# A change to a kernel

A Trainium2 kernel in raw Bass. Each change is traced through the code before it is run; then its result is given, and at the end why.

## The inputs

From the reference program:

~~~python
D_MODEL = 2048
BATCH = 1
SEQ = 256
DEPTH = 1
MIX_WIDTH = D_MODEL
ATTN_WIDTH = MIX_WIDTH // 2
LRU_WIDTH = MIX_WIDTH - ATTN_WIDTH
HEAD_DIM = 64
N_Q_HEADS = ATTN_WIDTH // HEAD_DIM
N_KV_HEADS = 4
Q_PER_KV = N_Q_HEADS // N_KV_HEADS
WINDOW = 128
BLOCK = 128
ROPE_THETA = 10000.0
LRU_BLOCK = 64
N_LRU_BLOCKS = LRU_WIDTH // LRU_BLOCK
CONV_WIDTH = 4
CONV_PAD_LEFT = 2
CONV_PAD_RIGHT = CONV_WIDTH - 1 - CONV_PAD_LEFT
LRU_C = 8.0
PEER_HEADS = 8
PEER_QDIM = 256
PEER_HALF = PEER_QDIM // 2
N_KEYS = 128
N_EXPERTS = N_KEYS * N_KEYS
PEER_TOPK = 16
PEER_CHUNK = 128
EPS = 1e-6
NEG = -1e30
Q_COLS = N_Q_HEADS * HEAD_DIM
KV_COLS = N_KV_HEADS * HEAD_DIM
IN_COLS = Q_COLS + 2 * KV_COLS + 2 * LRU_WIDTH
DEPTH_2 = 2
N_A_LAYERS = DEPTH_2 // 2
N_B_LAYERS = DEPTH_2 - N_A_LAYERS
SSD_EXPAND = 2
SSD_D_INNER = SSD_EXPAND * D_MODEL
SSD_HEAD_DIM = 64
SSD_N_HEADS = SSD_D_INNER // SSD_HEAD_DIM
SSD_N_GROUPS = 8
SSD_HEADS_PER_GROUP = SSD_N_HEADS // SSD_N_GROUPS
def setup_inputs(seed=0):
    out = dict(first_inputs(seed))
    for name, value in second_inputs(seed + 1).items():
        if name != "x":
            out[name + "_2"] = value
    return out
def setup_inputs(seed=0):
    import zlib
    import numpy as np
    out = dict(_drawn_inputs(seed))
    spreads = {}
    factors = {'sink': 8.0,
     'fwd_ba': 8.0,
     'fwd_bx': 8.0,
     'bwd_ba': 8.0,
     'bwd_bx': 8.0,
     'g_attn_out': 4.927,
     'g_lru_out': 5.356,
     'g_ffn': 8.0,
     'ada_b_2': 6.647,
     'ln_g_2': 3.938,
     'ln_b_2': 4.016,
     'a_conv_b_2': 8.0,
     'a_D_2': 8.0,
     'a_norm_g_2': 8.0}
    for name, (base, spread) in spreads.items():
        noise = np.random.default_rng([zlib.crc32(name.encode()), seed]).standard_normal(out[name].shape)
        drawn = base * np.exp(spread * noise) if base else spread * noise
        out[name] = __import__('jax').numpy.asarray(drawn.astype(out[name].dtype))
    for name, factor in factors.items():
        out[name] = (out[name] * factor).astype(out[name].dtype)
    return out
~~~

## The kernel

This version passes the check below. Parts that the changes do not touch are left out, as marked.

~~~python
from contextlib import ExitStack
import numpy as np
import concourse.bass as bass
from concourse import mybir
ALU = mybir.AluOpType
ACT = mybir.ActivationFunctionType
AX = mybir.AxisListType
F32 = mybir.dt.float32
F32R = mybir.dt.float32r
BF16 = mybir.dt.bfloat16
U32 = mybir.dt.uint32
ds = bass.ds
P = 128
S = 256
# ... lines 15 to 21 left out
NQ, HD, NKV = 16, 64, 4
QC = NQ * HD
# ... lines 24 to 90 left out
        self.eng, self.sem, self.n = eng, sem, 0
# ... lines 92 to 98 left out
    def wait(self, back=0):
# ... lines 100 to 111 left out
def build(nc, a, out):
    ctx = ExitStack()
    with ctx:
# ... lines 115 to 119 left out
        def sem(name):
            if name not in names:
                names[name] = ctx.enter_context(nc.semaphore(name))
            return names[name]
        PS = psum("PS", [P, 8, 512])
# ... lines 125 to 163 left out
        sm = sb("sm", [P, 8, 3, 4], F32, mixer)
# ... lines 165 to 182 left out
        sinkb = sb("sinkb", [P, NQ], F32, mixer)
# ... lines 184 to 310 left out
        dve_link = sem("dve_link")
# ... lines 312 to 316 left out
        def rotate(eng, link, tt, src, heads, outs):
# ... lines 318 to 327 left out
            for o in outs:
                link.post(eng.tensor_tensor(o[:, :, 0:32], tmp[0], tmp[1], ALU.subtract))
                link(eng.tensor_tensor(o[:, :, 32:64], tmp[2], tmp[3], ALU.add))
        def rotate_queries(eng, link, tt):
            rotate(eng, link, tt, qn[:, tt, :], NQ, [qn[:, tt, :].rearrange("p (h d) -> p h d", d=HD)])
# ... lines 333 to 383 left out
        def _(pool):
# ... lines 385 to 388 left out
            pool.dma_start(sinkb[:, :], a["sink"].partition_broadcast(P)).then_inc(sem("window_loaded"), 16)
# ... lines 390 to 393 left out
            def low(body, u):
                pool.wait_ge(hi_done, 4 * body + u + 1)
                pool.tensor_tensor(w_lo[:, u, :], raw[:, u, :], w_hi[:, u, :].bitcast(F32), ALU.subtract)\
# ... lines 397 to 464 left out
        def _(pe):
# ... lines 466 to 563 left out
            pe.wait_ge(sem("bd_loaded"), 128)
            def gate_unit(n):
                kind, pair = GATE_UNITS[n]
                pe.wait_ge(dve_free, 2 + DVE_BLOCKS["rec"] + 2 * pair + 2)
                if n >= 2:
                    pe.wait_ge(sem("unit_read"), n - 1)
                for c in range(2):
                    last = pe.matmul(PS[:, 6 + n % 2, c * S:c * S + S], wbd[:, kind, 2 * pair + c, :],
                                     convT[:, 2 * pair + c, :], start=True, stop=True)
                last.then_inc(sem("unit_done"), 1)
            def gate_units(tile):
                if tile < 8:
                    gate_unit(2 * tile)
                    gate_unit(2 * tile + 1)
            token_columns(0, FIRST_BODY["q"], 2, 1, after=gate_units)
            token_columns(0, FIRST_BODY["kv"], 0, 2)
            steps = [(tt, g) for tt in range(TT) for g in range(NKV)]
            def gate_half(s):
                b, h = divmod(s, 2)
                if h == 0 and b < 2:
                    pe.wait_ge(sem("q_out"), 2)
                elif h == 0:
                    pe.wait_ge(act_free, ACT_BLOCKS["gate"] + b + 1)
                pe.wait_ge(lo_done, 4 * FIRST_BODY["gate"] + s + 1)
                for k in range(8):
                    w = slice(k * P, k * P + P)
                    last = three(PS[:, 2 + b % 2, 0:S], w_hi[:, s % 4, w], w_lo[:, s % 4, w],
                                 xt_hi[:, 8 * h + k, :], xt_lo[:, 8 * h + k, :], h == 0 and k == 0, h == 1 and k == 7)
                last.then_inc(tile_used, 1)
            def turn_heads():
                pe.wait_ge(sem("q_out"), 2)
                pe.wait_ge(sem("unit_read"), 16)
                pe.wait_ge(sem("rope_done"), 1)
                for tt in range(TT):
                    for c in range(QC // P):
                        pe.transpose(PS[:, 4 + c // 2, (c % 2) * S + tt * P:(c % 2) * S + tt * P + P],
                                     qn[:, tt, c * P:c * P + P], ident)
                    for g in range(NKV):
                        last = pe.transpose(PS[:, g // 2, (g % 2) * S + tt * P:(g % 2) * S + tt * P + P],
                                            kdup[:, tt, g, :, :].rearrange("p a d -> p (a d)"), ident)
                last.then_inc(sem("qk_turned"), 1)
            def scores(n):
                tt, g = steps[n]
                if n:
                    pe.wait_ge(sem("scores_read"), n)
                else:
                    pe.wait_ge(sem("qkT_done"), 2)
                for i in range(2):
                    for par in range(2):
                        h = slice(64 * par, 64 * par + 64)
                        last = pe.matmul(PS[:, par, i * S:i * S + S],
                                         qT[h, 2 * g + i, tt * P:tt * P + P], kT[h, g, :], start=True, stop=True)
                last.then_inc(sem("scores_done"), 1)
            def turn_probs(n):
                pe.wait_ge(sem("probs_done"), n + 1)
                if n:
                    pe.wait_ge(sem("pT_done"), n)
                for i in range(4):
                    for kc in range(2):
                        last = pe.transpose(PS[:, 4 + i // 2, ((i % 2) * 2 + kc) * P:((i % 2) * 2 + kc + 1) * P],
                                            pr[:, i, kc * P:kc * P + P], ident)
                last.then_inc(sem("p_turned"), 1)
            def values(n):
                tt, g = steps[n]
                pe.wait_ge(sem("pT_done"), n + 1)
                if n:
                    pe.wait_ge(sem("attn_out"), n)
                for i in range(4):
                    for kc in range(2):
                        last = pe.matmul(PS[:, 6, i * HD:i * HD + HD], pT[:, 2 * i + kc, :],
                                         kvn[:, kc, NKV * HD + g * HD:NKV * HD + g * HD + HD],
                                         start=kc == 0, stop=kc == 1, skip_group_check=True)
                last.then_inc(sem("pv_done"), 1)
            for s in range(16):
                gate_half(s)
                if s == 2:
                    turn_heads()
                if s in VALUES_AT:
                    values(VALUES_AT.index(s))
                if s in TURN_AT:
                    turn_probs(TURN_AT.index(s))
                if s in SCORES_AT:
                    scores(SCORES_AT.index(s))
            spare_products(16, 7)
            values(6)
            turn_probs(7)
            spare_products(8, 7)
            values(7)
            def recurrent_sum():
                pe.wait_ge(sem("y_low"), LC)
                pe.wait_ge(sem("lru_squared"), 1)
                for c in range(LC):
                    last = pe.matmul(PS[:, 7, 0:S], ones, rr[:, 1, c, :], start=c == 0, stop=c == LC - 1)
                last.then_inc(sem("lru_summed"), 1)
            def out_tile(t, rows=range(TT)):
                half, m = t // 16, t % 16
                pe.wait_ge(lo_done, 4 * FIRST_BODY["w_out"] + t + 1)
                if half == 0:
                    pe.wait_ge(sem("y_low"), m + 1)
                for tt in rows:
                    for g in range(2):
                        o = PS[:, 4 * half + 2 * tt + g, :]
                        t_, c = slice(tt * P, tt * P + P), slice(g * 512, g * 512 + 512)
                        pe.matmul(o, y_hi[:, m, t_], w_hi[:, t % 4, c], start=m == 0, stop=False,
                                  skip_group_check=True)
                        pe.matmul(o, y_lo[:, m, t_], w_hi[:, t % 4, c], start=False, stop=False,
                                  skip_group_check=True)
                        last = pe.matmul(o, y_hi[:, m, t_], w_lo[:, t % 4, c], start=False, stop=m == 15,
                                         skip_group_check=True)
                return last
            spare_products(22, 7)
            pe.wait_ge(sem("diag_done"), 2)
            for c in range(LC):
                for tt in range(TT):
                    last = pe.matmul(PS[:, 4 + c // 2, (c % 2) * S + tt * P:(c % 2) * S + tt * P + P],
                                     yn[:, tt, c * P:c * P + P], diag[:, tt, :], start=True, stop=True)
                if c % 2:
                    last.then_inc(sem("y_turned"), 1)
            pe.wait_ge(act_free, 2 + ACT_BLOCKS["gate"] + 8)
            pe.wait_ge(sem("scores_read"), 8)
            for t in range(30):
                if t == 16:
                    pe.wait_ge(sem("lru_root"), 1)
                out_tile(t).then_inc(tile_used, 1)
                if t == 4:
                    recurrent_sum()
            out_tile(30, (0,))
            out_tile(31, (0,)).then_inc(sem("first_rows"), 1)
            out_tile(30, (1,)).then_inc(tile_used, 1)
            out_tile(31, (1,)).then_inc(tile_used, 1)
            pe.wait_ge(sem("x_half"), 3)
            spare_products(28, 4)
            pe.wait_ge(sem("x1_done"), 1)
            pe.wait_ge(sem("diag_done"), 3)
            turn(1, lambda tt: diag[:, tt, :])
            turned_blocks("w_pq", act_free, ACT_BLOCKS["w_pq"], 1)
            pe.wait_ge(sem("keys_loaded"), 16)
            def score_keys(tt):
                if tt == 0:
                    pe.wait_ge(act_free, 2 + ACT_BLOCKS["w_pq"] + 16)
                else:
                    pe.wait_ge(sem("scores_out"), 1)
                for i in range(2 * PH):
                    last = pe.matmul(PS[:, 4 - 2 * tt + i // 4, (i % 4) * NK:(i % 4 + 1) * NK],
                                     pqT[:, i, tt * P:tt * P + P], skT[:, i, :], start=True, stop=True)
                last.then_inc(sem("keys_scored"), 1)
            def up_body(name, j):
                for b in range(2):
                    pe.wait_ge(act_free, 2 * j + (ACT_BLOCKS[name] + b + 1))
                    block_product(name, j, b, PS[:, b, 0:S])
            for b in range(2):
                pe.wait_ge(act_free, ACT_BLOCKS["up0"] + b + 1)
                block_product("up0", 0, b, PS[:, b, 0:S])
                score_keys(b)
            with pe.Fori(1, 12) as j:
                up_body("up0", j)
            pe.wait_ge(sem("slots_done"), 1)
            pe.wait_ge(sem("scores_out"), 2)
            for what in range(3):
                for tt in range(TT):
                    last = pe.transpose(PS[:, 2 + what, tt * P:tt * P + P],
                                        slots[:, what, tt * PH:(tt + 1) * PH, :].rearrange("p h k -> p (h k)"), ident)
            last.then_inc(sem("slots_turned"), 1)
            with pe.Fori(12, 16) as j:
                up_body("up0", j)
            pe.wait_ge(sem("route_over"), 2)
# ... lines 730 to 1071 left out
        def _(act):
# ... lines 1073 to 1184 left out
            def probs(n):
                act.wait_ge(sem("max_done"), n + 1)
                if n:
                    act.wait_ge(sem("p_turned"), n)
                act.activation(sm[:, n, 1, :], sm[:, n, 1, :], ACT.Exp).then_inc(sem("sink_exp"), 1)
                for i in range(4):
                    last = act.activation(pr[:, i, :], sc[:, i, :], ACT.Exp, bias=sm[:, n, 0, i:i + 1],
                                          accum_out=sm[:, n, 2, i:i + 1])
# ... lines 1193 to 1204 left out
            for s in range(16):
                gate_half(s)
                if s == 2:
                    act.wait_ge(sem("qk_turned"), 1)
                    act.activation(qT[:, :, :].rearrange("p c s -> p (c s)"),
                                   PS[:, 4:8, :].rearrange("p b n -> p (b n)"), ACT.Copy).then_inc(sem("qkT_done"), 1)
                    act.activation(kT[:, :, :].rearrange("p c s -> p (c s)"),
                                   PS[:, 0:2, :].rearrange("p b n -> p (b n)"), ACT.Copy).then_inc(sem("qkT_done"), 1)
# ... lines 1213 to 1508 left out
        def _(dve):
            link = Chain(dve, dve_link)
            def low(body, u):
                dve.wait_ge(hi_done, 4 * body + u + 1)
                dve.tensor_tensor(w_lo[:, u, :], raw[:, u, :], w_hi[:, u, :].bitcast(F32), ALU.subtract)\
# ... lines 1514 to 1527 left out
            def turned(n, scale, bias=None, ahead=None):
                if not bias:
                    for c in range(KC):
# ... lines 1531 to 1533 left out
                        dve.scalar_tensor_tensor(xt_lo[:, c, :], PS[:, c % 8, 0:S], scale(c),
                                                 xt_hi[:, c, :].bitcast(F32), ALU.mult, ALU.subtract)\
# ... lines 1536 to 1544 left out
                for c in range(KC):
# ... lines 1546 to 1548 left out
                    dve.tensor_tensor(xt_lo[:, c, :], xtmp[:, c % 2, :], xt_hi[:, c, :].bitcast(F32), ALU.subtract)\
                        .then_inc(xt_lo_done, 1)
            def balanced(n, scale, bias, ahead=None):
                for c in range(KC):
# ... lines 1553 to 1563 left out
                    dve.tensor_tensor(xt_lo[:, c, :], xtmp[:, c % 2, :], xt_hi[:, c, :].bitcast(F32), ALU.subtract)\
# ... lines 1565 to 1592 left out
                for t in range(4):
                    d = t - centre
                    if d < 0:
                        link(dve.scalar_tensor_tensor(o[:, -d:S], src[:, 0:S + d], weight(t), o[:, -d:S], ALU.mult, ALU.add))
                    if d > 0:
                        link(dve.scalar_tensor_tensor(o[:, 0:S - d], src[:, d:S], weight(t), o[:, 0:S - d], ALU.mult, ALU.add))
            dve.memset(stat[:, 11:12], 1.0).then_inc(sem("root_operand"), 1)
            dve.sem_inc(dve_free, 2)
            dve.wait_ge(consts_loaded, 16)
            dve.wait_ge(params_loaded, 16)
            row_norms(1)
            def first_low(c):
                if c % 4 == 3:
                    low(0, c // 4)
            turned(0, lambda c: pc[:, PC["g_mix"] + c:PC["g_mix"] + c + 1], ahead=first_low)
            lam = pc[:, PC["lam"]:PC["lam"] + 2 * LC]
            link(dve.tensor_scalar(spl[:, 0, :], lam, -1.0, None, ALU.mult))
            dve.scalar_tensor_tensor(spl[:, 1, :], lam, -1.0, lam, ALU.mult, ALU.min).then_inc(sem("lam_ready"), 1)
            dve.wait_ge(sem("lam_exp"), 1)
            softplus(spl[:, 5, :], spl[:, 0, :], spl[:, 1, :], spl[:, 2, :], spl[:, 3, :], spl[:, 4, :])
            link(dve.tensor_scalar(half_b[:, :], pc[:, PC["gate_b"]:PC["gate_b"] + 4 * LC], 0.5, None, ALU.mult))
            link(dve.tensor_scalar(spl[:, 6, :], spl[:, 5, :], 8.0, None, ALU.mult))
            dve.tensor_scalar(spl[:, 7, :], spl[:, 5, :], -8.0, None, ALU.mult).then_inc(sem("spl_done"), 1)
            def recurrent(i, b):
                convolve(one(convT, i), PS[:, b, 0:S], lambda t: pc[:, ds(4 * i + (PC["conv_w"] + t), 1)], 2)
                link(dve.tensor_scalar(one(convT, i), one(convT, i), pc[:, ds(i + PC["conv_b"], 1)], None, ALU.add))
                dve.sem_inc(dve_free, 1)
            recurrent.links = 5
            bodies("rec", recurrent)
            wide = lambda t: t.rearrange("p c s -> p (c s)")
            def inputs(dr):
                x = ii[:, dr, :, :]
                dve.wait_ge(sem("unit_read"), 12 + 4 * dr)
                link(dve.scalar_tensor_tensor(wide(x), wide(x), 1.0, wide(convT[:, :, :]), ALU.add, ALU.mult))
            def decay_squares(dr):
                dve.wait_ge(sem("decays_done"), dr + 1)
                if dr:
                    dve.wait_ge(sem("one_minus_done"), dr)
                link(dve.tensor_tensor(convT[:, :, :], aa[:, dr, :, :], aa[:, dr, :, :], ALU.mult))
            def one_minus(dr):
                dve.scalar_tensor_tensor(wide(rr[:, dr, :, :]), wide(convT[:, :, :]), 1.0, wide(rr[:, dr, :, :]),
                                         ALU.add, ALU.mult).then_inc(sem("one_minus_done"), 1)
                edge = 0 if dr == 0 else S - 1
                link(dve.memset(aa[:, dr, :, edge:edge + 1], 0.0))
            def drive(dr):
                x = ii[:, dr, :, :]
                dve.wait_ge(sem("root_done"), dr + 1)
                link(dve.scalar_tensor_tensor(wide(x), wide(x), 0.5, wide(rr[:, dr, :, :]), ALU.mult, ALU.mult))
            def scan(dr):
                a0, u0, o0 = wide(aa[:, dr, :, :]), wide(ii[:, dr, :, :]), wide(rr[:, dr, :, :])
                if dr:
                    a0, u0, o0 = a0[:, ::-1], u0[:, ::-1], o0[:, ::-1]
                link(dve.tensor_tensor_scan(o0, a0, u0, 0.0, ALU.mult, ALU.add))
            f = FIRST_BODY["q"] + 1
            q_work = {9: lambda: inputs(0), 10: lambda: inputs(1), 13: lambda: decay_squares(0), 14: lambda: one_minus(0)}
            for i in range(16):
                low(f + i // 4, i % 4)
                if i in q_work:
                    q_work[i]()
            f = FIRST_BODY["kv"] + 1
            dve.wait_ge(sem("window_loaded"), 32)
            def queries_rotated(tt):
                dve.wait_ge(sem("q_out"), tt + 1)
                rotate_queries(dve, link, tt)
            kv_work = {0: lambda: decay_squares(1), 1: lambda: one_minus(1), 2: lambda: queries_rotated(0),
                       4: lambda: queries_rotated(1)}
            def keys_rotated():
                dve.wait_ge(sem("kv_out"), 1)
                for tt in range(TT):
                    rotate_keys(dve, link, tt)
                dve.sem_inc(sem("rope_done"), 1)
            kv_work[6] = keys_rotated
            for i in range(8):
                low(f + i // 4, i % 4)
                if i in kv_work:
                    kv_work[i]()
            drive(0)
            steps = [(tt, g) for tt in range(TT) for g in range(NKV)]
            def maxima(n):
                tt, g = steps[n]
# ... lines 1673 to 1685 stand in the diff
                dve.wait_ge(sem("probs_done"), n + 1)
                link(dve.tensor_tensor(sm[:, n, 1, :], sm[:, n, 1, :], sm[:, n, 2, :], ALU.add))
                link(dve.reciprocal(sm[:, n, 1, :], sm[:, n, 1, :]))
                dve.wait_ge(sem("pv_done"), n + 1)
                o = yn[:, tt, g * S:(g + 1) * S].rearrange("p (i r d) -> p r i d", i=2, r=2)
                dve.tensor_tensor(o, PS[:, 6, 0:S].rearrange("p (r i d) -> p r i d", r=2, i=2),
                                  sm[:, n, 1, :].rearrange("p (r i) -> p r i", r=2).unsqueeze(3)
                                  .to_broadcast([P, 2, 2, HD]), ALU.mult).then_inc(sem("attn_out"), 1)
# ... lines 1694 to 1699 stand in the diff
                if s in SCORES_AT:
                    maxima(SCORES_AT.index(s))
                if s in gate_work:
                    gate_work[s]()
            head_rows(6)
            head_rows(7)
            row_norms(2)
            for c in range(LC):
                dve.wait_ge(sem("y_high"), 2 * (c // 2) + 2)
                dve.scalar_tensor_tensor(y_lo[:, c, :], PS[:, 4 + c // 2, (c % 2) * S:(c % 2) * S + S],
                                         pc[:, PC["g_attn"] + c:PC["g_attn"] + c + 1],
                                         y_hi[:, c, :].bitcast(F32), ALU.mult, ALU.subtract).then_inc(sem("y_low"), 1)
            dve.wait_ge(sem("gate_done"), 1)
            dve.tensor_tensor(convT[:, :, :], rr[:, 0, :, :], gateT[:, :, :], ALU.mult).then_inc(sem("y_mixed"), 1)
            def recurrent_scaled(c):
                dve.scalar_tensor_tensor(convT[:, c, :], convT[:, c, :], pc[:, PC["g_lru"] + c:PC["g_lru"] + c + 1],
                                         rstdb[:, 1, :], ALU.mult, ALU.mult).then_inc(sem("y_lru_done"), 1)
            def recurrent_low(c):
                dve.wait_ge(sem("y_high"), LC + c + 1)
                dve.tensor_tensor(y_lo[:, LC + c, :], convT[:, c, :], y_hi[:, LC + c, :].bitcast(F32), ALU.subtract)\
                    .then_inc(sem("y_low"), 1)
            def add_columns(tt, half):
                x = X[:, tt, half * TILE:half * TILE + TILE]
                dve.tensor_tensor(x, x, banks(4 * half + 2 * tt, 2), ALU.add).then_inc(sem("x_half"), 1)
            f = FIRST_BODY["w_out"] + 1
            dve.wait_ge(lo_done, 4 * f)
            for t in range(30):
                low(f + t // 4, t % 4)
                if t == 4:
                    dve.wait_ge(sem("lru_root"), 1)
                    link(dve.reciprocal(rstdb[:, 1, :], rstdb[:, 0, :]))
                    recurrent_scaled(0)
                    for c in range(LC):
                        if c + 1 < LC:
                            recurrent_scaled(c + 1)
                        recurrent_low(c)
                if t in (17, 18):
                    if t == 17:
                        dve.wait_ge(tile_used, 4 * FIRST_BODY["w_out"] + 16)
                    add_columns(t - 17, 0)
            dve.wait_ge(sem("first_rows"), 1)
            add_columns(0, 1)
            dve.wait_ge(tile_used, 4 * FIRST_BODY["w_out"] + 32)
            add_columns(1, 1)
            low(f + 7, 2)
            dve.wait_ge(sem("x_half"), 4)
            dve.sem_inc(sem("x1_done"), 1)
            dve.wait_ge(sem("x_squared"), 6)
            dve.tensor_tensor(stat[:, 0:2], stat[:, 0:2], stat[:, 14:16], ALU.add).then_inc(sem("sums_added"), 1)
            row_norms(3)
            def last_low(c):
                if c == 8:
                    low(f + 7, 3)
            turned(1, lambda c: pc[:, PC["g_ffn"] + c:PC["g_ffn"] + c + 1], ahead=last_low)
            bodies("w_pq")
            def best(values, left, o_values, o_indices, n):
                for i in range(n):
                    link.post(dve.max(o_values(i)[:, 0:8], values(i)))
                link.wait()
                for i in range(n):
                    link.post(dve.max_index(o_indices(i)[:, 0:8], o_values(i)[:, 0:8], values(i)))
                    link.post(dve.match_replace(left(i), o_values(i)[:, 0:8], values(i), -3.0e38))
                link.wait()
                for i in range(n):
                    link.post(dve.max(o_values(i)[:, 8:16], left(i)))
                link.wait()
                for i in range(n):
                    link.post(dve.max_index(o_indices(i)[:, 8:16], o_values(i)[:, 8:16], left(i)))
                link.wait()
            def best_keys(tt):
                k = 2 * PH * tt
                dve.wait_ge(sem("scores_out"), tt + 1)
                rest = cand[:, PH:2 * PH, :, :].rearrange("p g x y -> p (g x y)") if tt == 0 \
                    else pqT[:, 0:PH, :].rearrange("p c s -> p (c s)")
                best(lambda i: score[:, k + i, :], lambda i: rest[:, i * NK:i * NK + NK], lambda i: topv[:, k + i, :],
                     lambda i: topi[:, k + i, :], 2 * PH)
            for tt in range(TT):
                best_keys(tt)
            keyed = lambda t: t.rearrange("p (g h k) -> p g h k", h=2, k=TOPK)
            sixteen, topf, second = PS[:, 5, 0:TOPK], keyed(PS[:, 6, :]), keyed(PS[:, 7, :])
# ... lines 1780 to 1796 left out
            link(dve.tensor_tensor(selh[:, 0, :, :].bitcast(F32), pick[:, :, :],
                                   pick[:, :, 0:1].to_broadcast([P, G, TOPK]), ALU.subtract))
# ... lines 1799 to 1813 left out
            link(dve.tensor_tensor(rest, PS[:, 4, 0:S], slot_gate[:, 0, :], ALU.subtract))
            link(dve.tensor_copy(slot_gate[:, 1, :], rest))
            dve.tensor_tensor(slot_gate[:, 2, :], rest, slot_gate[:, 1, :], ALU.subtract)\
# ... lines 1817 to 1889 left out
            def stage_hid(quarter, chunk, seq, u):
                dve.wait_ge(stage_hi_done, seq + (CHUNKS[f"down{quarter}"] + 1))
                dve.tensor_tensor(st(st_lo, st2_lo, u), one(hid[quarter % 2], chunk), st(st_hi, st2_hi, u).bitcast(F32),
                                  ALU.subtract).then_inc(stage_lo_done, 1)
# ... lines 1894 to 1994 left out
            for half in range(2):
                k = slice(half * 8, half * 8 + 8)
                dve.tensor_tensor(w_dt_lo[:, k, :], w_dt[:, k, :], w_dt_hi[:, k, :].bitcast(F32), ALU.subtract)\
# ... lines 1998 to 2093 left out
            def chunk_low(c):
# ... lines 2095 to 2100 left out
                dve.tensor_tensor(o, xbc[:, c, :], y_h.bitcast(F32), ALU.subtract).then_inc(stage_lo_done, 1)
# ... lines 2102 to 2235 left out
            def shifted_low(c):
                dve.wait_ge(xt_hi_done, 4 * KC + c + 1)
                link.wait()
                dve.tensor_tensor(xt2_lo[:, c, :], xtmp[:, c % 2, :], xt2_hi[:, c, :].bitcast(F32), ALU.subtract)\
# ... lines 2240 to 2289 left out
            def head_low(h):
                dve.wait_ge(sem("o_high"), h + 1)
                dve.tensor_tensor(o_lo[:, h, :], PS[:, 7, S:2 * S], o_hi[:, h, :].bitcast(F32), ALU.subtract)\
# ... lines 2293 to 2357 left out
def lay_out(i):
# ... lines 2359 to 2402 left out
    o["sink"] = c(i["sink"][0].reshape(NKV, 2, 2).transpose(0, 2, 1)).reshape(NQ)
# ... lines 2404 to 2469 left out
~~~

## The check

Each version is built for the chip and then run in the instruction-level simulator with its race detector on. The run must end, and the outputs must be finite and agree with the reference within bounds. A version can fail by a data race, a semaphore race, a deadlock, NaN or inf, wrong values, a read of memory that it has not written, or a refusal by the build. The simulator fills memory that was never written with NaN and refuses most reads of bytes that still belong to an earlier tile.

## Change 1, to the kernel above

~~~diff
--- before.py
+++ after.py
@@ -1673,13 +1673,14 @@
                 dve.wait_ge(sem("scores_done"), n + 1)
                 if n:
                     dve.wait_ge(sem("probs_done"), n)
+                sinks = PS[:, 7, 4 * g:4 * g + 4]
                 window = cw[:, CW["window"] + tt * S:CW["window"] + (tt + 1) * S].unsqueeze(1).to_broadcast([P, 4, S])
                 dve.scalar_tensor_tensor(sc[:, :, :], banks(0, 2).rearrange("p (h s) -> p h s", s=S),
                                          HD ** -0.5, window, ALU.mult, ALU.add).then_inc(sem("scores_read"), 1)
                 dve.wait_ge(sem("scores_read"), n + 1)
                 link(dve.tensor_reduce(sm[:, n, 0, :], sc[:, :, :], AX.X, ALU.max))
-                link(dve.tensor_tensor(sm[:, n, 0, :], sm[:, n, 0, :], sinkb[:, 4 * g:4 * g + 4], ALU.max))
-                link(dve.tensor_tensor(sm[:, n, 1, :], sinkb[:, 4 * g:4 * g + 4], sm[:, n, 0, :], ALU.subtract))
+                link(dve.tensor_tensor(sm[:, n, 0, :], sm[:, n, 0, :], sinks, ALU.max))
+                link(dve.tensor_tensor(sm[:, n, 1, :], sinks, sm[:, n, 0, :], ALU.subtract))
                 dve.tensor_scalar(sm[:, n, 0, :], sm[:, n, 0, :], -1.0, None, ALU.mult).then_inc(sem("max_done"), 1)
             def head_rows(n):
                 tt, g = steps[n]
@@ -1694,6 +1695,8 @@
             def both_directions():
                 link(dve.tensor_tensor(rr[:, 0, :, :], rr[:, 0, :, :], rr[:, 1, :, :], ALU.add))
             gate_work = {2: lambda: scan(0), 4: lambda: drive(1), 6: lambda: scan(1), 8: both_directions}
+            dve.wait_ge(sem("qkT_done"), 2)
+            link(dve.tensor_copy(PS[:, 7, 0:NQ], sinkb[:, :]))
             for s in range(16):
                 if s in VALUES_AT:
                     head_rows(VALUES_AT.index(s))
~~~

### Trace

1. The diff, hunk by hunk.
 - `maxima(n)`: new view `sinks = PS[:, 7, 4 * g:4 * g + 4]`, 16 bytes of bank 7 on 128 partitions.
 - Its two `tensor_tensor` lines read `sinks` in place of `sinkb[:, 4 * g:4 * g + 4]`, for max and for subtract.
 - Before the 16-step loop: a DVE wait for `qkT_done` >= 2, then a linked `tensor_copy` of `sinkb` into `PS[:, 7, 0:NQ]`, 16 columns.

2. Are the operands legal? `PS` is `[P, 8, 512]` with 2 KiB banks, so 512 four-byte columns. The copy writes columns 0 to 15; g = 0, 1, 3 read 0:4, 4:8 and 12:16. The Trainium skill's PSUM page allows VectorE at most one tensor input from PSUM. Max takes `sm` (SBUF) with `sinks`; subtract takes `sinks` with `sm`. One each, and both outputs are SBUF. The copy writes a 4-byte type. Legal.

3. Is the source ready? Pool loads `sinkb` with 16 on `window_loaded`; DVE waits for 32 before the rotations, ahead of the copy. The copy goes through `link`, as do the reduction, max and subtract of `maxima`. `maxima(0)` also waits for `scores_done` and for its own `scores_read` before the sink reads. The whole chain body is left out, but the link after the copy matches the one used for dependent steps elsewhere. Values copied are the same 16 sinks, so arithmetic is unchanged while bank 7 is left alone.

4. Could the early bank 7 users clash with the copy? `gate_unit(n)` writes bank 6 + n % 2, so n = 1, 3, ..., 15 use bank 7. `turn_heads` waits `unit_read` >= 16, then increments `qk_turned`; ACT waits for that before both `qkT_done` increments. DVE waits for 2. Thus the last unit's write and read precede the copy. Closed by `pe.wait_ge(sem("unit_read"), 16)`.

5. Could the new wait hang? `turn_heads` needs `q_out` 2, `unit_read` 16 and `rope_done` 1. The last is posted by `keys_rotated`, at kv step 6, before the copy. PE runs only `gate_half(0..2)` first, whose low halves are computed on DVE in its kv loop, before the copy. `scan(0)` at DVE s = 2 is not among the printed requirements. No cycle appears.

6. PE banks inside the 16 steps: `gate_half` uses 2 + b % 2, hence 2 and 3; `scores` uses 0 and 1; `turn_probs` uses 4 and 5; `values` uses 6. For n = 0 and a middle n = 3, nothing printed in the loop touches bank 7.

7. What about the last trip, n = 7? After its loop PE issues `spare_products(16, 7)`, then `values(6)`, `turn_probs(7)`, `spare_products(8, 7)`. The body of `spare_products` is left out. Its calls `(16, 7)`, `(8, 7)`, `(22, 7)` and `(28, 4)` read as a count and a bank: 7 is otherwise idle in this phase, and 28 cannot be one of 8 banks. So the first three of these calls are matmuls writing bank 7.

8. What holds the first such call behind `maxima(7)`? DVE reads bank 7 there only after `scores_done` >= 8, the increment of `scores(7)`, issued in the PE loop. A PE wait that proves those reads finished is `pe.wait_ge(sem("probs_done"), n + 1)` with n = 7: ACT's `probs(7)` waits `max_done` >= 8. That wait stands in `turn_probs(7)`, after the 16 spare products.

9. Does an earlier wait cover it indirectly? In-loop `turn_probs(6)` requires `probs_done` 7, hence `max_done` 7. `values(5)` requires `attn_out` 5, from `head_rows(4)`. `scores(7)` requires `scores_read` 7. None reaches `max_done` 8. From b = 2 on the `gate_half` waits concern `act_free` and `lo_done`; at b = 7 the former asks for `ACT_BLOCKS["gate"] + 8`, while the post-loop wait for all blocks asks 2 more. Their ACT producers around the last steps are partly left out, yet no printed line ties them to the eighth maximum.

10. Consequence: right after `scores(7)` and the remaining gate work PE can write bank 7 while DVE still runs the long masked-score operation, the reduction, then the two sink reads. The PSUM page says TensorE writing and VectorE reading one bank and quadrant together is a collision, disjoint columns included. An overwritten sink would also be wrong, but the missing order is met first. The second call, `(8, 7)`, follows `probs_done` 8 and is safe.

11. Ranking: operand rules, initialization, the early units and the new wait close. The unordered pair is `spare_products(16, 7)` against the `sinks` reads of `maxima(7)`, so the forecast is a data race reported by the detector. What remains uncertain is only the unseen `spare_products` body and the left-out ACT order.

Verdict before the run: it fails with a data race (chance of passing: 6 in 100).

### Result

The version failed with a data race.

~~~text
PsumBankConflict: PSUM bank conflict (core 0): DVE READ(PS) and the earlier PE WRITE(PS) both use PSUM bank 7, partitions 0-31, and nothing orders them: the earlier instruction is PE instruction #1303 and engine DVE is only synchronized with PE instructions through #1249.
Prior Instruction I-3338 :  PE Matmult out=[dt.float32@PS_set+3584:[[4096, 128], [1, 256]]] in=[dt.float32r@xt_hi_set+3840:[[4096, 128], [1, 256]], dt.float32r@xt_hi_set+3840:[[4096, 128], [1, 128]]] start_tensor_calc=True stop_tensor_calc=True tile_size=(128, 128) tile_position=(0, 0) 
Current Instruction I-17889 : DVE TensorTensor wait:S[dve_link]>=131 out=[dt.float32@sm_set+84:[[96, 128], [1, 4]]] in=[dt.float32@sm_set+84:[[96, 128], [1, 4]], dt.float32@PS_set+3596:[[4096, 128], [1, 4]]] op=AluOpType.max  update:S[dve_link]++1
~~~

## Trying a fix

Step 8 found this fault. PE #1303 writes PS+3584, bank 7 column 0, as step 7's spare product; the DVE max reads PS+3596 (g = 3) with sm+84 (n = 7), synchronized only through #1249. PE needs `max_done` >= 8 before `spare_products(16, 7)`; later bank 7 writers follow it.

~~~diff
--- before.py
+++ after.py
@@ -645,4 +645,5 @@
                 if s in SCORES_AT:
                     scores(SCORES_AT.index(s))
+            pe.wait_ge(sem("max_done"), 8)
             spare_products(16, 7)
             values(6)
~~~

The eighth `max_done` follows both linked `sinks` reads, so the wait puts the spare writes after them. `maxima(7)` needs `scores_done` 8 and `probs_done` 7, and the DVE steps before it need at most `values(5)`; PE issues all of that inside its loop, so no cycle appears. The sinks stay in PSUM. The remaining risk is a left-out user of bank 7 on ACT, or a left-out line that touches `max_done`; both look unlikely. Chance of passing: 90 in 100.

The patched version passed the check.

The pass confirms that the wait before `spare_products(16, 7)` orders the reported pair and that no deadlock follows; the patched version was not run on a chip. The try says that PE issues all that `maxima(7)` needs, but `probs_done` 7 does not come from PE itself: it follows ACT's `probs(6)`, which waits for `p_turned` 6, and PE posts that inside its loop. The patch cures the fault and keeps the change whole. It gives up the overlap of those products with `maxima(7)`. Moving the call after `turn_probs(7)` would also serve. The bodies of `spare_products` and the contents of `VALUES_AT` are left out, so the tries leaned on likely readings there.

## Why change 1 failed

The rule comes from the message and the Trainium skill's PSUM page: a TensorE write and a VectorE read of one bank and quadrant must be ordered, whatever columns they touch. Before the change the sinks stayed in SBUF as `sinkb`, so the bank 7 filler matmuls needed no order against `maxima`. On a chip an overlap raises `PSUM_COLLISION` and returns wrong data, and an early write destroys the sinks (not run).

The trace in hindsight. The forecast was right and reached the real cause; steps 7 to 10 decided it.

Step 6 is false: "nothing printed in the loop touches bank 7". `turn_heads`, called at s = 2, writes `PS[:, 4 + c // 2, ...]` for c up to 7, so c = 6 and 7 fill bank 7. Step 4 omits this writer too. What closes it is the DVE wait for `qkT_done` 2, since ACT's copy of `PS[:, 4:8, :]` gives one of the two increments.

Step 7 guessed the arguments of the left-out `spare_products`; the bank 7 write with `xt_hi` operands supports that guess. Steps 5 and 9 also leaned on left-out ACT lines. The failing run settles that no unseen ACT wait ordered the reported pair, and the patched version that a wait for the eighth `max_done` does.

To carry over. When data moves from SBUF into a PSUM bank, list every access to that bank by the other engines, in the quadrants that the data occupies, filler matmuls and transposes included. For each that writes the data's own columns, find what orders it before the copy or after the last read. Any other access by another engine may also fall between the copy and the last read, if it is ordered against the copy and against every VectorE read of that bank, since disjoint columns and reads against reads collide too.
